# A change to a kernel

A Trainium2 kernel in Tile for eight cores. Each change is traced through the code before it is run; then its result is given, and at the end why.

## The inputs

From the reference program:

~~~python
D_MODEL = 1024
BATCH = 1
SEQ = 512
DEPTH = 1
MIX = D_MODEL // 2
GM_CHUNK = 128
GM_GROUPS = 4
GM_GW = MIX // GM_GROUPS
CONV_WIDTH = 4
LRU_BLOCKS = 8
LRU_BW = MIX // LRU_BLOCKS
LRU_C = 8.0
N_HEADS = 8
HEAD_DIM = MIX // N_HEADS
N_KV = 2
HPG = N_HEADS // N_KV
CMP_LEN = 32
CMP_STRIDE = 16
SLC_LEN = 64
SLC_TOPN = 8
WIN = 512
Q_BLOCK = 128
NSA_Q = N_HEADS * HEAD_DIM
NSA_KV = N_KV * HEAD_DIM
POOL_WINDOWS = (2, 4, 8, 16)
POOL_GROUPS = len(POOL_WINDOWS)
POOL_GW = MIX // POOL_GROUPS
N_BRANCH = 4
N_GROUPS = 4
EXPERTS_PER_GROUP = 4
N_EXPERTS = N_GROUPS * EXPERTS_PER_GROUP
EXPERT_TOPK = 2
D_EXPERT = D_MODEL // 2
EPS = 1e-6
NEG_INF = -1e30
FORCE_SCORE = 1e6
IN_SPLITS = (MIX, MIX, MIX, MIX, NSA_Q, 6 * NSA_KV, 3 * N_HEADS, MIX, N_BRANCH * D_MODEL)
N_IN = sum(IN_SPLITS)
kernel_name = 'hybrid_gated_mixers_hier_moe'
_gather_bg = jax.vmap(jax.vmap(_gather_blocks))
~~~

The reference program's inputs, by name, type and shape, before any split over the cores:

~~~text
x: bfloat16 [1, 512, 1024]
norm1_g: bfloat16 [1, 1024]
w_in: bfloat16 [1, 1024, 7960]
gm_norm_g: bfloat16 [1, 512]
gm_ws: bfloat16 [1, 4, 128, 128]
gm_b: bfloat16 [1, 4, 128]
conv_w: bfloat16 [1, 4, 512]
conv_b: bfloat16 [1, 512]
lru_wa: bfloat16 [1, 8, 64, 64]
lru_ba: bfloat16 [1, 512]
lru_wx: bfloat16 [1, 8, 64, 64]
lru_bx: bfloat16 [1, 512]
lru_lambda: bfloat16 [1, 512]
cmp_pe: bfloat16 [1, 2, 32, 64]
cmp_w1: bfloat16 [1, 2, 2, 2048, 64]
cmp_w2: bfloat16 [1, 2, 2, 64, 64]
pool_w: bfloat16 [1, 4, 128, 128]
pool_scale: bfloat16 [1, 512]
w_branch: bfloat16 [1, 4, 512, 1024]
w_out: bfloat16 [1, 1024, 1024]
norm2_g: bfloat16 [1, 1024]
router_w_group: bfloat16 [1, 1024, 4]
router_b_group: bfloat16 [1, 4]
router_w_expert: bfloat16 [1, 1024, 16]
router_b_expert: bfloat16 [1, 16]
moe_w_gate: bfloat16 [1, 16, 1024, 512]
moe_w_up: bfloat16 [1, 16, 1024, 512]
moe_w_down: bfloat16 [1, 16, 512, 1024]
final_norm_g: bfloat16 [1024]
~~~

## The kernel

This version passes the check below. Parts that the changes do not touch are left out, as marked.

~~~python
import ml_dtypes
import numpy as np
import concourse.bass as bass
from concourse import mybir
from concourse.libnrt import PhysicalAddress, get_dma_mask_from_physical, logical_to_physical_core_id
BF = mybir.dt.bfloat16
F16 = mybir.dt.float16
F32 = mybir.dt.float32
ACT = mybir.ActivationFunctionType
ALU = mybir.AluOpType
X = mybir.AxisListType.X
ALL = ("core_a", "core_b", "hbm")
QUAD = ("core_a", "core_b")
GROUPS = [list(range(8))]
EPS = 1e-6
NEG = -1e30
OFF = 1000.0
def input_shard_spec():
    return {
        "x": (None, ALL, None),
        "gm_norm_g": (None, ALL),
        "gm_ws": (None, QUAD, None, None),
# ... lines 23 to 36 left out
def const_tables():
# ... lines 38 to 43 left out
    before = (i[:, None] < i[None, :]).astype(np.float32)
# ... lines 45 to 48 left out
    pair = (i[:, None] % 64 == i[None, :] % 64).astype(np.float32)
    valid = (t[:, :, 0] >= 31).astype(np.float32)
    quad = (i[:, None] // 4 == i[None, :] // 4).astype(np.float32)
    cf = np.concatenate([pair, valid, quad], 1)
    pools = []
    for w in (2, 4, 8, 16):
# ... lines 55 to 66 left out
def kernel(tc, ins, outs):
    nc = tc.nc
    V, A, P, G, S = nc.vector, nc.scalar, nc.tensor, nc.gpsimd, nc.sync
    ins = {k: v[:] for k, v in ins.items()}
    out = outs[0]
    tb, th, tf, tp = const_tables()
    t_cb = nc.inline_tensor(tb, name="const_bf16")
    t_ch = nc.inline_tensor(th, name="const_f16")
    t_cf = nc.inline_tensor(tf, name="const_f32")
    t_cp = nc.inline_tensor(tp, name="const_pool")
    ET = mybir.EngineType
    SYNC = mybir.DependencyInfo(mybir.DependencyClass.Sync, mybir.DependencyReason.DATA)
# ... lines 79 to 81 left out
    ):
        def st(name, shape, dt, tag=None):
            return sb.tile(shape, dt, name=name, tag=tag or name)
        pending, issued = [], []
        def queue(dst, src):
            pending.append((dst, src))
        def pump(n, after=None, depth=800):
            for _ in range(min(n, len(pending))):
                dst, src = pending.pop(0)
                size = 1
                for d in dst.shape:
                    size *= d
                d = S.dma_start(out=dst, in_=src)
                if after is not None:
                    tc.add_manual_dep(d.ins, after.ins.name, SYNC, reason="pace the weight loads")
                ahead = size / 512
                for kb, prev in reversed(issued):
                    ahead += kb
                    if ahead > depth:
                        tc.add_manual_dep(d.ins, prev.ins.name, SYNC, reason="pace the weight loads")
                        break
                issued.append((size / 512, d))
        psp = tc.psum_pool(name="ps", bufs=1)
        psp_pool = psp.__enter__()
        def pt_(tag, shape, dt=F32):
            return psp_pool.tile(shape, dt, name="ps" + tag, tag=tag, bufs={"s": 4, "t": 1, "o": 1, "b": 2}[tag])
# ... lines 108 to 115 left out
        before, ones, upto = cb[:, 384:512], cb[:, 512:640], cb[:, 640:768]
        idh, iota = ch[:, 0:128], ch[:, 128:256]
        pair, valid, quad = cf[:, 0:128], cf[:, 128:132], cf[:, 132:260]
        perm = st("perm", [128, 2, 2, 128], F32)
        hc = st("hc", [128, 5], F32)
# ... lines 121 to 124 left out
        nhalf, epsc, epsu = hc[:, 0:1], hc[:, 1:2], hc[:, 4:5]
        A.activation(out=hc[:, 3:4], in_=hc[:, 2:3], func=ACT.Sqrt)
        A.dma_start(out=cf[:], in_=t_cf[:, :])
        def gain(name, src, eng):
            g = st(name, [128, 512], BF)
            for h in range(2):
                eng.dma_start(
                    out=g[64 * h : 64 * h + 64], in_=src[:, 512 * h : 512 * h + 512].to_broadcast([64, 512])
                )
            return g
        g1 = gain("g1", ins["norm1_g"], A)
        A.dma_start(out=ch[:], in_=t_ch[:, :])
        hi = slice(64, 128)
        rec = st("rec", [128, 515], F16)
        hid = st("hid", [128, 32], F16)
        vcD = st("vcD", [128, 4, 64], F16)
        prm = st("prm", [10, 128], BF)
        G.memset(rec[hi, 0:3], 0.0)
        G.memset(hid[:, 31:32], 0.0)
        G.memset(prm[:], 0.0)
        G.memset(vcD[:], 0.0)
        G.memset(perm[:], 0.0)
        w1 = st("w1", [128, 32, 128], BF)
# ... lines 148 to 155 left out
        def wload(dst, base, var, n):
            queue(dst, win[:, :, bass.ds(var + base, n)])
# ... lines 158 to 171 left out
        wload(wM[:, :, 320:323], 3328, S.snap(pid * 3), 3)
        queue(wax[hi, 0], ins["lru_wa"][0, 0])
        queue(wax[hi, 1], ins["lru_wx"][0, 0])
        n_tok = len(pending)
        queue(ws[:], ins["gm_ws"][0, 0])
# ... lines 177 to 187 left out
        gb = st("gb", [64, 128], BF)
        queue(gb[:], ins["gm_b"][0].to_broadcast([64, 128]))
        wload(wT[:, :, 0, 0], 0, c64, 64)
        wload(wT[:, :, 0, 1], 1024, c64, 64)
# ... lines 192 to 199 left out
        for h in range(2):
            queue(g2[64 * h : 64 * h + 64], ins["norm2_g"][:, 512 * h : 512 * h + 512].to_broadcast([64, 512]))
        for c in range(4):
            queue(g3[c:128:4], ins["final_norm_g"].unsqueeze(0)[:, 256 * c : 256 * c + 256].to_broadcast([32, 256]))
        wr = st("wr", [128, 8, 20], BF)
        queue(wr[:, :, 0:4], ins["router_w_group"][0].rearrange("(k p) g -> p k g", p=128))
        queue(wr[:, :, 4:20], ins["router_w_expert"][0].rearrange("(k p) g -> p k g", p=128))
        br = st("br", [64, 20], BF)
        queue(br[:, 0:4], ins["router_b_group"].to_broadcast([64, 4]))
        queue(br[:, 4:20], ins["router_b_expert"].to_broadcast([64, 16]))
        wo = st("wo", [128, 8, 1024], BF)
        wov = ins["w_out"][0].rearrange("(k p) d -> p k d", p=128)
# ... lines 212 to 224 left out
        for e in range(2):
            v = ins["moe_w_down"][0, ev[e]].rearrange("o (k p) f -> p (o k) f", p=128)
            for k in range(4):
                queue(wd[:, e, k : k + 1], v[:, k : k + 1])
        def rms(srcs, tag, tot, scale=1.0, hidden=None, up=1.0, pairs=pair):
            sq = st("sq" + tag, [128, 512], F32, "sq")
            ss = st("ss" + tag, [128, len(srcs)], F32)
            w = srcs[0].shape[1]
            for j, src in enumerate(srcs):
                A.activation(
                    out=sq[:, w * j : w * j + w], in_=src, func=ACT.Square, scale=scale, accum_out=ss[:, j : j + 1]
                )
            for j in range(len(srcs)):
# ... lines 238 to 240 left out
            rs = st("rs" + tag, [128, 2], F32)
            A.activation(out=rs[:, 0:1], in_=tot[:], func=ACT.Sqrt, scale=1.0 / 1024 / up**2, bias=epsc if up == 1.0 else epsu)
            V.reciprocal(rs[:, 1:2], rs[:, 0:1])
            return rs[:, 1:2]
        hn = st("hn", [128, 512], F16)
# ... lines 246 to 253 left out
        A.dma_start(out=prm[0:4, 64:128], in_=ins["conv_w"][0])
        A.dma_start(out=prm[8:9, 0:64], in_=ins["gm_norm_g"])
        A.dma_start(out=prm[9:10, 0:64], in_=ins["pool_scale"])
        A.activation(out=hc[:, 3:4], in_=hc[:, 2:3], func=ACT.Softplus)
        ready = V.tensor_copy(
            out=hT[:].rearrange("p (h k) t -> p k h t", h=2), in_=hp[:].rearrange("p k (h t) -> p k h t", h=2)
        )
        H = st("H", [128, 8, 8, 64], F16)
# ... lines 262 to 278 left out
        pump(n_tok, after=ready)
        def proj(j, p=None, ks=range(8)):
            p = p or pt_("b", [128, 512])
            for k in ks:
                P.matmul(p[:], wT[:, k, j].rearrange("p a b -> p (a b)"), Hk[k], start=k == 0, stop=k == 7)
            return p
        pC = proj(2, ks=range(4))
        pB = proj(1, ks=range(4))
        proj(2, pC, range(4, 8))
        mine = st("kv", [128, 512], F16)
        halves = [
            V.tensor_copy(out=mine[:, 0:256], in_=pC[:, 0:256]),
            A.copy(out=mine[:, 256:512], in_=pC[:, 256:512]),
        ]
        for arm in tc.SwitchCoreId([ET.Pool]):
            rank = arm.logical % 8
            chip = [logical_to_physical_core_id(arm.logical - rank + r, arm.node_id_4) for r in range(8)]
            group = chip[rank // 4 * 4 : rank // 4 * 4 + 4]
            if rank % 4 < 3:
                for to in group:
                    at = PhysicalAddress.from_phys(to, node_id=arm.node_id_4)
                    cc.remote_dma(
                        shared[rank % 4][:], mine[:], remote_sem=cc.sems[2 + rank % 4], pid=at.pnc, routing_id=at.rid,
                        dma_engine_mask=get_dma_mask_from_physical(chip[rank], to),
                    )
            for k in range(3):
                cc.wait_inc(
                    cc.sems[2 + k], get_dma_mask_from_physical(group[k], chip[rank]).bit_count(),
                    acquire=[shared[k][:]],
                )
        exchange.__exit__(None, None, None)
        pump(n_mix - n_tok, after=halves[0])
        prp = pt_("s", [128, 10], BF)
        P.transpose(prp[:], prm[:], idb[0:10, 0:10])
        lf = st("lf", [128, 10], F32)
        V.tensor_copy(out=lf[:], in_=prp[:])
        lb = st("lb", [128, 5], F32)
        A.activation(out=lb[hi, 2:3], in_=lf[hi, 7:8], func=ACT.Softplus, scale=-1.0)
        A.activation(out=hc[:, 3:4], in_=hc[:, 2:3], func=ACT.Exp)
        cw = st("cw", [128, 4, 64], BF)
        V.tensor_tensor(
            cw[hi], idb[hi, 64:128].unsqueeze(1).to_broadcast([64, 4, 64]),
            lf[hi, 0:4].unsqueeze(2).to_broadcast([64, 4, 64]), ALU.mult,
        )
        gmn, psc = lf[0:64, 8:9], lf[0:64, 9:10]
        proj(1, pB, range(4, 8))
        qT = st("qT", [128, 512], F16)
        V.tensor_copy(out=rec[hi, 3:515], in_=pB[hi])
        A.mul(qT[0:64], pB[0:64], 0.125)
        V.tensor_scalar(lb[hi, 0:2], lf[hi, 5:7], 0.5, None, ALU.mult)
        V.tensor_scalar(lb[hi, 3:4], lb[hi, 2:3], -4.0, None, ALU.mult)
        V.tensor_scalar(lb[hi, 4:5], lb[hi, 2:3], 4.0, None, ALU.mult)
        V.tensor_copy(out=qT[64:128], in_=qT[0:64])
        yT = pt_("o", [64, 512])
        nmx = st("nmx", [128, 4, 2], F32)
        rsum = st("rsum", [128, 4, 3], F32)
        coef = st("coef", [128, 4, 3], F32)
        gt = st("gt", [128, 4, 3], F32)
        M = st("M", [128, 4, 324], F16)
        sS, pr, pT = {}, {}, {}
        def scores(i):
            n = 128 * (i + 1)
            sS[i] = [pt_("s", [128, 512]) for a in range(2)]
            for a in range(2):
                lo = slice(64 * a, 64 * a + 64)
                P.matmul(
                    sS[i][a][:, 0:n], qT[lo, 128 * i : n], kT[lo, 0:n], start=True, stop=False, skip_group_check=True
                )
            for a in range(2):
                P.matmul(sS[i][a][:, n - 128 : n], idb, dmask, start=False, stop=True, skip_group_check=True)
            for a in range(2):
                V.tensor_reduce(nmx[:, i, a : a + 1], sS[i][a][:, 0:n], X, ALU.max, negate=True)
        def expo(i):
            n = 128 * (i + 1)
            pr[i] = [sb.tile([128, 512], F16, name="pr%d" % a, bufs=2) for a in range(2)]
            for a in range(2):
                A.activation(
                    out=pr[i][a][:, 0:n], in_=sS[i][a][:, 0:n], func=ACT.Exp, bias=nmx[:, i, a : a + 1],
                    accum_out=rsum[:, i, 1 + a : 2 + a],
                )
        def gates():
            A.activation(out=gt[:], in_=M[:, :, 320:323], func=ACT.Tanh, scale=0.5)
        def weigh(i):
            n = 128 * (i + 1)
            V.reciprocal(coef[:, i, 1:3], rsum[:, i, 1:3])
            V.scalar_tensor_tensor(coef[:, i, 1:3], gt[:, i, 1:3], 1.0, coef[:, i, 1:3], ALU.add, ALU.mult)
            for a in range(2):
                V.tensor_scalar(pr[i][a][:, 0:n], pr[i][a][:, 0:n], coef[:, i, 1 + a : 2 + a], None, ALU.mult)
        def flip(i, eng):
            tp = pt_("t", [128, 2, 4, 128], F16)
            for a in range(2):
                for j in range(i + 1):
                    P.transpose(tp[:, a, j], pr[i][a][:, 128 * j : 128 * j + 128], idh)
            pT[i] = sb.tile([128, 2, 4, 128], F16, name="pT", bufs=2)
            (A.copy if eng is A else V.tensor_copy)(out=pT[i][:, :, 0 : i + 1], in_=tp[:, :, 0 : i + 1])
        P.matmul(yT[:], vcD[:, 0], Hk[0], start=True, stop=False, skip_group_check=True)
        def pv(i):
            for a in range(2):
                for j in range(i + 1):
                    P.matmul(
                        yT[:, 128 * i : 128 * i + 128], M[:, j, 64 * a : 64 * a + 64], pT[i][:, a, j],
                        start=False, stop=False, skip_group_check=True,
                    )
        def tokens(i, eng):
            p = pt_("s", [128, 195])
            for k in range(8):
                P.matmul(p[:], Hk[k][:, 128 * i : 128 * i + 128], wM[:, k, 128:323], start=k == 0, stop=k == 7)
            (A.copy if eng is A else V.tensor_copy)(out=M[:, i, 128:323], in_=p[:])
        tg = [st("tg%d" % n, [128, 512], F16) for n in range(4)]
        gate_ps = {}
        def branch_gate(n, tag="b", act=True):
            p = pt_(tag, [128, 512])
            for k in range(8):
                P.matmul(p[:], wmg[:, k, n], Hk[k], start=k == 0, stop=k == 7)
            gate_ps[n] = p
            if act:
                gate_tanh(n)
        def gate_tanh(n):
            A.activation(out=tg[n][:], in_=gate_ps[n][:], func=ACT.Tanh, scale=0.5)
        tokens(0, V)
        tokens(1, V)
        xcp = pt_("b", [128, 512])
        for k in range(4):
            P.matmul(xcp[hi], cw[hi, k], rec[hi, k : k + 512], start=k == 0, stop=k == 3)
        xc = st("xc", [128, 512], F16)
        A.activation(out=xc[hi], in_=xcp[hi], func=ACT.Identity, bias=lf[hi, 4:5])
        tokens(2, V)
        tokens(3, V)
        scores(0)
        rp, ip = pt_("b", [128, 512]), pt_("b", [128, 512])
        P.matmul(rp[hi], wax[hi, 0], xc[hi], start=True, stop=True)
        P.matmul(ip[hi], wax[hi, 1], xc[hi], start=True, stop=True)
        scores(1)
        tr, ti = st("tr", [128, 512], F32), st("ti", [128, 512], F32)
        gates()
        expo(0)
        A.activation(out=tr[hi], in_=rp[hi], func=ACT.Tanh, bias=lb[hi, 0:1], scale=0.5)
        tp = pt_("t", [128, 4, 128], F16)
        for j in range(4):
            P.transpose(tp[:, j], vT[:, 128 * j : 128 * j + 128], idh)
        weigh(0)
        V.tensor_copy(out=M[:, :, 0:128], in_=tp[:])
        la, lt = st("la", [128, 512], F32), st("lt", [128, 512], F32)
        expo(1)
        A.activation(out=ti[hi], in_=ip[hi], func=ACT.Tanh, bias=lb[hi, 1:2], scale=0.5)
        branch_gate(3, act=False)
        scores(2)
        flip(0, V)
        weigh(1)
        A.activation(out=la[hi], in_=tr[hi], func=ACT.Exp, bias=lb[hi, 3:4], scale=lb[hi, 3:4])
        A.activation(out=lt[hi], in_=tr[hi], func=ACT.Tanh, bias=lb[hi, 4:5], scale=lb[hi, 4:5])
        a2 = st("a2", [128, 512], F32)
        G.tensor_tensor(a2[hi], la[hi], la[hi], ALU.mult)
        G.tensor_tensor(a2[hi], a2[hi], lt[hi], ALU.mult)
        G.tensor_tensor(a2[hi], a2[hi], lt[hi], ALU.add)
        expo(2)
        scores(3)
        kc = st("kc", [128, 2, 32, 16], F16)
        cTv = cT[:].rearrange("p (n l) -> p n l", l=16)
        pep = pt_("s", [128, 32], BF)
        P.transpose(pep[:], per[:].rearrange("l c d -> l (c d)"), idb[0:32, 0:32])
        V.tensor_copy(out=kc[:, 0, 0:31], in_=cTv[:, 0:31])
        V.tensor_copy(out=kc[:, 1, 0:31], in_=cTv[:, 1:32])
        V.tensor_copy(out=kc[:, :, 31], in_=pep[:].rearrange("p (j l) -> p j l", j=2))
        flip(1, V)
        expo(3)
        pv(0)
        hq = pt_("s", [128, 512])
        for l in range(32):
            P.matmul(hq[:, 0:32], w1[:, l], kc[:, l // 16, :, l % 16], start=l == 0, stop=l == 31)
        weigh(2)
        gate_tanh(3)
        branch_gate(1)
        flip(2, V)
        pv(1)
        weigh(3)
        V.scalar_tensor_tensor(ti[hi], ti[hi], 1.0, xc[hi], ALU.add, ALU.mult)
        wsp = pt_("s", [128, 128], BF)
        P.transpose(wsp[:], ws[:], idb)
        wsT = st("wsT", [128, 128], BF)
        V.tensor_tensor(wsT[:], wsp[:], upto, ALU.mult)
        for x in range(2):
            for c in range(2):
                G.tensor_copy(
                    out=perm[:, x, c].rearrange("k (t h c) -> k h t c", h=2, c=2)[:, :, :, c],
                    in_=idh.rearrange("k (h x t) -> k h x t", h=2, x=2)[:, :, x],
                )
        pv(2)
        flip(3, V)
        A.activation(out=a2[hi], in_=a2[hi], func=ACT.Sqrt)
        pA = proj(0)
        hb = st("hb", [128, 1], F32)
        V.tensor_copy(out=hb[:], in_=hq[:, 31:32])
        A.activation(out=hid[:, 0:31], in_=hq[:, 0:31], func=ACT.Gelu_apprx_tanh, bias=hb[:])
        vg = st("vg", [128, 4, 64], F16)
        A.activation(out=vg[:], in_=M[:, :, 128:192], func=ACT.Gelu_apprx_tanh)
        pdp = pt_("b", [128, 512])
        for i in range(4):
            sl = slice(128 * i, 128 * i + 128)
            xd = M[:, i, 192:320]
            P.matmul(pdp[:, sl], xd, pband[:, 0:128] if i == 0 else pband[:, 128:256], start=True, stop=i == 0)
            if i:
                P.matmul(pdp[:, sl], M[:, i - 1, 192:320], pband[:, 256:384], start=False, stop=True)
        kcp = pt_("s", [128, 512])
        P.matmul(kcp[0:64, 0:32], w2[0:64], hid[0:64], start=True, stop=True)
        kcT = st("kcT", [64, 32], F16)
        hid4 = st("hid4", [128, 4, 32], F16)
        V.tensor_copy(out=hid4[64:128], in_=hid[64:128].unsqueeze(1).to_broadcast([64, 4, 32]))
        V.tensor_copy(out=kcT[:], in_=kcp[0:64, 0:32])
        vcp = pt_("s", [128, 64])
        P.matmul(vcp[:], hid4[64:128].rearrange("p a b -> p (a b)"), w2[64:128], start=True, stop=True)
        vsq = st("vsq", [128, 4, 64], F32)
        vss = st("vss", [128, 4], F32)
        V.tensor_tensor(vsq[:], vg[:], vg[:], ALU.mult)
        V.tensor_reduce(vss[:], vsq[:], X, ALU.add)
        vsa = st("vsa", [128, 8, 4], F32)
        vr = st("vr", [128, 4], F32)
        with tc.collective(replica_groups=GROUPS, shared_outs=[vsa[:]], sems=1) as cc:
            inc = cc.remote_dma_broadcast_einops(vsa[:], vss[:], remote_sem=cc.sems[0], repeat="R p f -> S p R f")
            cc.wait_inc(cc.sems[0], inc, acquire=[vsa[:]])
        V.scalar_tensor_tensor(ti[hi], a2[hi], 0.5, ti[hi], ALU.mult, ALU.mult)
        pd = st("pd", [128, 512], F16)
        V.tensor_copy(out=pd[:], in_=pdp[:])
        ug = st("ug", [128, 512], F16)
        A.activation(out=ug[:], in_=pA[:], func=ACT.Gelu_apprx_tanh)
        scp = pt_("s", [128, 4, 32])
        P.matmul(scp[:].rearrange("p i n -> p (i n)"), idb, cmask, start=True, stop=False, skip_group_check=True)
        for i in range(4):
            P.matmul(
                scp[:, i], qT[0:64, 128 * i : 128 * i + 128], kcT[:], start=False, stop=i == 3, skip_group_check=True
            )
        pv(3)
        cmx = st("cmx", [128, 4], F32)
        V.tensor_reduce(cmx[:], scp[:], X, ALU.max)
        csb = st("csb", [128, 4, 32], F32)
        V.tensor_tensor(csb[:], scp[:], cmx[:].unsqueeze(2).to_broadcast([128, 4, 32]), ALU.subtract)
        ydp = pt_("s", [64, 512])
        P.matmul(ydp[:], pw[:], pd[:], start=True, stop=True)
        yd = st("yd", [64, 512], F16)
        cpr = st("cpr", [128, 4, 32], F16)
        A.activation(out=cpr[:], in_=csb[:], func=ACT.Exp)
        A.mul(yd[:], ydp[:], psc)
        branch_gate(2)
        branch_gate(0)
        hs = st("hs", [128, 512], F32)
        V.tensor_tensor_scan(hs[hi], la[hi], ti[hi], 0.0, ALU.mult, ALU.add)
        for i in range(4):
            V.tensor_copy(out=vcD[32 * i : 32 * i + 32, i], in_=vcp[32 * i : 32 * i + 32])
        V.tensor_reduce(vr[:], vsa[:].rearrange("p r i -> p i r"), X, ALU.add)
        V.tensor_scalar(vr[:], vr[:], 1.0 / 512, EPS, ALU.mult, ALU.add)
        G.tensor_tensor(vr[:], vr[:], nhalf.to_broadcast([128, 4]), ALU.pow)
        yab = st("yab", [128, 512], F16)
        V.tensor_tensor(yab[hi], ug[hi], hs[hi], ALU.mult)
        V.tensor_reduce(rsum[:, :, 0], cpr[:], X, ALU.add)
        V.reciprocal(coef[:, :, 0], rsum[:, :, 0])
        V.scalar_tensor_tensor(coef[:, :, 0], gt[:, :, 0], 1.0, coef[:, :, 0], ALU.add, ALU.mult)
        V.tensor_tensor(coef[:, :, 0], coef[:, :, 0], valid, ALU.mult)
        V.tensor_tensor(cpr[:], cpr[:], coef[:, :, 0:1].to_broadcast([128, 4, 32]), ALU.mult)
        vn = st("vn", [128, 4, 64], F16)
        V.tensor_tensor(vn[:], vg[:], vr[:].unsqueeze(2).to_broadcast([128, 4, 64]), ALU.mult)
        cptp = pt_("s", [128, 128], F16)
        P.transpose(cptp[:], cpr[:].rearrange("p i n -> p (i n)"), idh)
        cpt = st("cpt", [128, 128], F16)
        V.tensor_copy(out=cpt[:], in_=cptp[:])
        for i in range(4):
            P.matmul(
                yT[:, 128 * i : 128 * i + 128], vcD[:, i], cpt[:], start=False, stop=True, skip_group_check=True
            )
        yc = st("yc", [64, 512], F16)
        V.tensor_scalar(yc[:], yT[:], 0.5, None, ALU.mult)
        acc = st("acc", [128, 512], F32)
        mrg = st("mrg", [128, 8, 64], F16)
        last = []
        def branch(n, tag, first=False, final=False):
            p = pt_(tag, [128, 512])
            for q in range(4):
                P.matmul(p[:], wb[:, n, q], Y[n][:, q], start=q == 0, stop=q == 3)
            if first:
                V.scalar_tensor_tensor(acc[:], tg[n][:], 1.0, p[:], ALU.add, ALU.mult)
            else:
                prod = sb.tile([128, 512], F32, name="prod", bufs=2)
                V.scalar_tensor_tensor(prod[:], tg[n][:], 1.0, p[:], ALU.add, ALU.mult)
                dst = mrg[:].rearrange("p s t -> p (s t)") if final else acc[:]
                last.append(V.tensor_tensor(dst, acc[:], prod[:], ALU.add))
        pump(n_out)
        Y = [st("Y%d" % n, [128, 4, 512], F16) for n in range(4)]
        with tc.collective(replica_groups=GROUPS, shared_outs=[y[:] for y in Y], sems=4) as cc:
            incs = {}
            def send_y(n, src):
                incs[n] = cc.remote_dma_broadcast_einops(
                    Y[n][:], src, remote_sem=cc.sems[n], repeat="R (p q) f -> S (R p) q f", sizes=dict(q=4)
                )
            send_y(3, yd[:])
            send_y(1, yab[hi])
            send_y(2, yc[:])
            mxp = pt_("s", [64, 512])
            for i in range(4):
                P.matmul(mxp[:, 128 * i : 128 * i + 128], vn[:, i], wsT[:], start=True, stop=True)
            mx = st("mx", [64, 4, 128], F32)
            V.scalar_tensor_tensor(
                mx[:], mxp[:].rearrange("p (i t) -> p i t", i=4), gmn,
                gb[:].unsqueeze(1).to_broadcast([64, 4, 128]), ALU.mult, ALU.add,
            )
            mixed = V.tensor_tensor(yab[0:64], mx[:].rearrange("p i t -> p (i t)"), ug[0:64], ALU.mult)
            send_y(0, yab[0:64])
            for n in (3, 1, 2, 0):
                cc.wait_inc(cc.sems[n], incs[n], acquire=[Y[n][:]])
        pump(6, after=mixed)
        branch(3, "b", first=True)
        branch(1, "b")
        branch(2, "s")
        branch(0, "b", final=True)
        A.activation(out=hc[:, 3:4], in_=hc[:, 2:3], func=ACT.Sqrt)
        psp.__exit__(None, None, None)
        psp = tc.psum_pool(name="ps2", bufs=1, reuse_waits="tile")
        psp_pool = psp.__enter__()
        def ps(shape, dt=F32, tag="b"):
            return psp_pool.tile(shape, dt, name="ps" + tag, tag=tag, bufs={"b": 6, "m": 2}[tag])
        def keep_warm(n):
            w = ps([128, 256])
            for _ in range(n):
                P.matmul(w[:], idh, ch[:], start=True, stop=True)
        MT = st("MT", [128, 8, 64], F16)
        with tc.collective(replica_groups=GROUPS, shared_outs=[MT[:]], sems=1) as cc:
            inc = cc.remote_dma_broadcast_einops(MT[:], mrg[:], remote_sem=cc.sems[0], rearrange="R p S f -> S p R f")
            cc.wait_inc(cc.sems[0], inc, acquire=[MT[:]])
        keep_warm(14)
        po = ps([128, 512])
        for h in range(2):
            r = slice(64 * h, 64 * h + 64)
            for rep in range(2):
                P.matmul(po[r], idb[r, r], x_sb[r], start=rep == 0, stop=False, skip_group_check=True)
        for k in range(8):
            for h in range(2):
                P.matmul(
                    po[64 * h : 64 * h + 64], MT[:, k], wo[:, k, 512 * h : 512 * h + 512],
                    start=False, stop=k == 7, skip_group_check=True,
                )
        pump(4, after=last[-1])
        hg = st("hg", [128, 512], F16)
        rs2 = rms([po[:]], "2", ps([128, 1]), 0.5, hidden=lambda: V.scalar_tensor_tensor(hg[:], po[:], 0.5 / 16, g2[:], ALU.mult, ALU.mult), up=16.0)
        h2 = st("h2", [128, 512], F32, "a2")
        A.mul(h2[:], po[:], 0.5)
        A.activation(out=hc[:, 3:4], in_=hc[:, 2:3], func=ACT.Exp)
        tn = st("tn", [128, 512], F16)
        V.tensor_scalar(tn[:], hg[:], rs2, None, ALU.mult)
        T = st("T", [128, 4, 2, 512], F16, "wmg")
        C = st("C", [128, 4, 2], F32)
        taken = st("taken", [128, 4, 16], BF)
        with tc.collective(replica_groups=GROUPS, shared_outs=[T[:], C[:], taken[:]], sems=3) as cc:
            inc = 0
            for h in range(2):
                inc += cc.remote_dma_broadcast_einops(
                    T[:, :, h], tn[64 * h : 64 * h + 64], remote_sem=cc.sems[0],
                    repeat="R (q p) f -> S (R p) q f", sizes=dict(q=4),
                )
            ttp = ps([128, 4, 128], F16)
            for k in range(4):
                P.transpose(ttp[:, k], hg[:, 128 * k : 128 * k + 128], idh)
            tt = st("tt", [128, 4, 2, 64], F16)
            V.tensor_copy(out=tt[:].rearrange("p k h t -> p (k h t)"), in_=ttp[:].rearrange("p k t -> p (k t)"))
            lgp = ps([64, 20])
            keep_warm(3)
            for k in range(8):
                P.matmul(lgp[:], tt[:, k % 4, k // 4], wr[:, k], start=k == 0, stop=k == 7)
            lg = st("lg", [64, 20], F32)
            V.scalar_tensor_tensor(lg[:], lgp[:], rs2[0:64], br[:], ALU.mult, ALU.add)
            r1 = st("r1", [64, 8], F32)
            V.tensor_reduce(r1[:, 0:1], lg[:, 0:4], X, ALU.max, negate=True)
            eg = st("eg", [64, 4], F32)
            A.activation(out=eg[:], in_=lg[:, 0:4], func=ACT.Exp, bias=r1[:, 0:1], accum_out=r1[:, 2:3])
            ngm = st("ngm", [64, 4], F32)
            V.tensor_scalar(ngm[:], lg[:, 0:4], r1[:, 0:1], 0.0, ALU.add, ALU.not_equal)
            em = st("em", [64, 16], F32)
            V.scalar_tensor_tensor(
                em[:].rearrange("p (g e) -> p g e", g=4), ngm[:].unsqueeze(2).to_broadcast([64, 4, 4]), NEG,
                lg[:, 4:20].rearrange("p (g e) -> p g e", g=4), ALU.mult, ALU.add,
            )
            top = st("top", [64, 8], F32)
            V.max(top[:], em[:])
            A.activation(out=r1[:, 4:5], in_=top[:, 0:1], func=ACT.Exp, scale=-1.0, bias=top[:, 1:2])
            cmb = st("cmb", [64, 16], F32)
            cm2 = st("cm2", [64, 16], F32)
            V.tensor_scalar(cmb[:], em[:], top[:, 0:1], None, ALU.is_equal)
            V.tensor_scalar(r1[:, 5:6], r1[:, 4:5], 1.0, r1[:, 2:3], ALU.add, ALU.mult)
            V.tensor_scalar(cm2[:], em[:], top[:, 1:2], r1[:, 4:5], ALU.is_equal, ALU.mult)
            V.reciprocal(r1[:, 6:7], r1[:, 5:6])
            V.tensor_tensor(cmb[:], cmb[:], cm2[:], ALU.add)
            gone = V.tensor_scalar(cmb[:], cmb[:], r1[:, 6:7], None, ALU.mult)
            inc2 = cc.remote_dma_broadcast_einops(
                C[:], cmb[:], remote_sem=cc.sems[1], rearrange="R (q p) (S e) -> S (R p) q e", sizes=dict(q=4, e=2)
            )
            picks = st("picks", [64, 16], BF)
            V.tensor_scalar(picks[:], cmb[:], 0.0, None, ALU.is_gt)
            inc3 = cc.remote_dma_broadcast_einops(
                taken[:], picks[:], remote_sem=cc.sems[2], repeat="R (q p) e -> S (R p) q e", sizes=dict(q=4)
            )
            cc.wait_inc(cc.sems[0], inc, acquire=[T[:]])
            cc.wait_inc(cc.sems[1], inc2, acquire=[C[:]])
            cc.wait_inc(cc.sems[2], inc3, acquire=[taken[:]])
        pump(99, after=gone)
        sums = [ps([128, 256], tag="m") for x in range(2)]
        def to_quarters(src, start, xc):
            for x, c in xc:
                P.matmul(
                    sums[x][:], perm[:, x, c], src[:, 256 * c : 256 * c + 256],
                    start=start and c == 0, stop=False, skip_group_check=True,
                )
        to_quarters(h2, True, [(0, 0), (0, 1), (1, 0), (1, 1)])
        keep_warm(6)
        msk = st("msk", [128, 4, 2], BF)
        V.tensor_scalar(msk[:], C[:], 0.0, None, ALU.is_gt)
        cw16 = st("cw16", [128, 4, 2], F16)
        pos = ps([128, 4, 2])
        P.matmul(
            pos[:].rearrange("p q e -> p (q e)"), before, msk[:].rearrange("p q e -> p (q e)"),
            start=True, stop=False, skip_group_check=True,
        )
        for j in range(3):
            P.matmul(
                pos[:, j + 1 : 4], ones, msk[:, j : j + 1].to_broadcast([128, 3 - j, 2]),
                start=False, stop=j == 2, skip_group_check=True,
            )
        keep_warm(3)
        pm = st("pm", [128, 4, 2], F16)
        V.scalar_tensor_tensor(pm[:], msk[:], -OFF, pos[:], ALU.mult, ALU.add)
        sel = st("sel", [128, 4, 2, 128], F16, "la")
        for q in range(4):
            V.tensor_tensor(
                sel[:, q], iota.unsqueeze(1).to_broadcast([128, 2, 128]),
                pm[:, q].unsqueeze(2).to_broadcast([128, 2, 128]), ALU.is_equal,
            )
        V.tensor_copy(out=cw16[:], in_=C[:])
        XT = st("XT", [128, 8, 2, 128], F16, "Y0")
# ... lines 713 to 719 left out
        for k in range(4):
            (V.tensor_copy if k % 2 else A.copy)(out=XT[:, k].rearrange("p e s -> p (e s)"), in_=first[k][:])
        for k2 in range(2, 4):
            p = ps([128, 2, 256])
            for kk in range(2):
                k = 2 * k2 + kk
                for q in range(4):
# ... lines 727 to 729 left out
                    )
            (V.tensor_copy if k2 % 2 else A.copy)(
                out=XT[:, 2 * k2 : 2 * k2 + 2].rearrange("p k e s -> p k (e s)"), in_=p[:]
            )
        selT = st("selT", [128, 2, 4, 128], F16, "tr")
        wsl = st("wsl", [128, 2], F32)
        wsp2 = ps([128, 2])
        for e in range(2):
            p = ps([128, 4, 128], F16)
            for q in range(4):
                P.transpose(p[:, q], sel[:, q, e], idh)
                P.matmul(wsp2[:, e : e + 1], sel[:, q, e], cw16[:, q, e : e + 1], start=q == 0, stop=q == 3)
            (V.tensor_copy if e else A.copy)(out=selT[:, e], in_=p[:])
        V.tensor_scalar(wsl[:], wsp2[:], 0.5, None, ALU.mult)
        cntp = ps([1, 16])
# ... lines 745 to 747 left out
        V.tensor_reduce(cnt[:], cntp[:], X, ALU.max)
        hd = st("hd", [128, 2, 4, 128], BF, "lt")
        o = st("o", [128, 2, 2, 512], BF, "Y1")
        for e in range(2):
# ... lines 752 to 758 left out
            sg = sb.tile([128, 4, 128], F32, name="sg", bufs=2)
            A.activation(out=sg[:], in_=pg[:], func=ACT.Tanh, scale=0.5)
            V.scalar_tensor_tensor(sg[:], sg[:], 1.0, pg[:], ALU.add, ALU.mult)
            V.tensor_tensor(hd[:, e], sg[:], pu[:], ALU.mult)
        for h in range(2):
            for e in range(2):
# ... lines 765 to 769 left out
                else:
                    A.mul(o[:, e, h], p[:], wsl[:, e : e + 1])
        def overflow():
            full = ps([128, 4, 16])
            P.matmul(
                full[:].rearrange("p q e -> p (q e)"), before, taken[:].rearrange("p q e -> p (q e)"),
                start=True, stop=False, skip_group_check=True,
            )
            for j in range(3):
                P.matmul(
                    full[:, j + 1 : 4], ones, taken[:, j : j + 1].to_broadcast([128, 3 - j, 16]),
                    start=False, stop=j == 2, skip_group_check=True,
                )
            late = st("late", [128, 4, 16], BF)
# ... lines 784 to 796 left out
            with tc.For_i(0, 16, 1) as e:
# ... lines 798 to 803 left out
                sg = st("sgo", [64, 512], F32, "sq")
                A.activation(out=sg[:], in_=pg[:], func=ACT.Tanh, scale=0.5)
                V.scalar_tensor_tensor(sg[:], sg[:], 1.0, pg[:], ALU.add, ALU.mult)
                V.tensor_tensor(sg[:], sg[:], pu[:], ALU.mult)
                ho = st("ho", [64, 512], BF, "tg0")
# ... lines 809 to 817 left out
                for h in range(2):
                    for f in range(4):
# ... lines 820 to 822 left out
                        )
                V.tensor_tensor(ex[:], ex[:], p[:], ALU.add)
            to_quarters(ex, False, [(0, 0), (0, 1), (1, 0), (1, 1)])
        lated = nc.dram_tensor("lated", [128, 64], BF)
        most = nc.values_load(cnt[0:1, 0:1], min_val=0, max_val=512)
        O = st("O", [128, 2, 8, 256], BF, "H")
        op = [st("op%d" % x, [128, 2, 4, 256], BF, "Y%d" % (2 + x)) for x in range(2)]
        fg = st("fg", [128, 2, 256], BF)
        F = st("F", [128, 2, 8, 256], BF, "wT")
        with tc.collective(replica_groups=GROUPS, shared_outs=[O[:], F[:]], sems=4) as cc:
            inco = []
            for x in range(2):
                for h in range(2):
                    for q in range(2):
# ... lines 837 to 842 left out
                        if x and h and q:
                            A.copy(out=op[x][:, q, 2], in_=p[:, 0])
                            V.tensor_copy(out=op[x][:, q, 3], in_=p[:, 1])
                        else:
                            (V.tensor_copy if q else A.copy)(out=op[x][:, q, 2 * h : 2 * h + 2], in_=p[:])
                inco.append(
                    sum(
# ... lines 850 to 856 left out
            with tc.If(most > 128):
                overflow()
            A.activation(out=hc[:, 3:4], in_=hc[:, 2:3], func=ACT.Sqrt)
            for x in range(2):
                cc.wait_inc(cc.sems[x], inco[x], acquire=[O[:, x]])
                for r in range(8):
                    P.matmul(sums[x][:], idb, O[:, x, r], start=False, stop=r == 7, skip_group_check=True)
                rs3 = rms([sums[x][:]], "3%d" % x, ps([128, 1]), pairs=quad)
                V.scalar_tensor_tensor(fg[:, x], sums[x][:], rs3, g3[:], ALU.mult, ALU.mult)
# ... lines 866 to 884 left out
~~~

## The check

Each version is built for the chip and then run in the instruction-level simulator with its race detector on. The run must end, and the outputs must be finite and agree with the reference within bounds. A version can fail by a data race, a semaphore race, a deadlock, NaN or inf, wrong values, a read of memory that it has not written, or a refusal by the build. The simulator fills memory that was never written with NaN and refuses most reads of bytes that still belong to an earlier tile. Tile gives a tile its slot at its first write; tiles of one tag take their slots in the order in which the code first writes them, while other ready work may be reordered; a deadlock over slots is found when the kernel is built.

## Change 1, to the kernel above

~~~diff
--- before.py
+++ after.py
@@ -402,37 +402,36 @@
             P.matmul(xcp[hi], cw[hi, k], rec[hi, k : k + 512], start=k == 0, stop=k == 3)
         xc = st("xc", [128, 512], F16)
         A.activation(out=xc[hi], in_=xcp[hi], func=ACT.Identity, bias=lf[hi, 4:5])
-        tokens(2, V)
-        tokens(3, V)
         scores(0)
         rp, ip = pt_("b", [128, 512]), pt_("b", [128, 512])
         P.matmul(rp[hi], wax[hi, 0], xc[hi], start=True, stop=True)
         P.matmul(ip[hi], wax[hi, 1], xc[hi], start=True, stop=True)
         scores(1)
         tr, ti = st("tr", [128, 512], F32), st("ti", [128, 512], F32)
-        gates()
         expo(0)
         A.activation(out=tr[hi], in_=rp[hi], func=ACT.Tanh, bias=lb[hi, 0:1], scale=0.5)
+        tokens(2, V)
         tp = pt_("t", [128, 4, 128], F16)
         for j in range(4):
             P.transpose(tp[:, j], vT[:, 128 * j : 128 * j + 128], idh)
+        V.tensor_copy(out=M[:, :, 0:128], in_=tp[:])
+        tokens(3, V)
+        la, lt = st("la", [128, 512], F32), st("lt", [128, 512], F32)
+        A.activation(out=la[hi], in_=tr[hi], func=ACT.Exp, bias=lb[hi, 3:4], scale=lb[hi, 3:4])
+        expo(1)
+        gates()
         weigh(0)
-        V.tensor_copy(out=M[:, :, 0:128], in_=tp[:])
-        la, lt = st("la", [128, 512], F32), st("lt", [128, 512], F32)
-        expo(1)
+        scores(2)
+        A.activation(out=lt[hi], in_=tr[hi], func=ACT.Tanh, bias=lb[hi, 4:5], scale=lb[hi, 4:5])
         A.activation(out=ti[hi], in_=ip[hi], func=ACT.Tanh, bias=lb[hi, 1:2], scale=0.5)
-        branch_gate(3, act=False)
-        scores(2)
-        flip(0, V)
-        weigh(1)
-        A.activation(out=la[hi], in_=tr[hi], func=ACT.Exp, bias=lb[hi, 3:4], scale=lb[hi, 3:4])
-        A.activation(out=lt[hi], in_=tr[hi], func=ACT.Tanh, bias=lb[hi, 4:5], scale=lb[hi, 4:5])
         a2 = st("a2", [128, 512], F32)
         G.tensor_tensor(a2[hi], la[hi], la[hi], ALU.mult)
-        G.tensor_tensor(a2[hi], a2[hi], lt[hi], ALU.mult)
-        G.tensor_tensor(a2[hi], a2[hi], lt[hi], ALU.add)
+        flip(0, V)
+        branch_gate(3, act=False)
+        weigh(1)
         expo(2)
         scores(3)
+        V.scalar_tensor_tensor(a2[hi], a2[hi], 1.0, lt[hi], ALU.add, ALU.mult)
         kc = st("kc", [128, 2, 32, 16], F16)
         cTv = cT[:].rearrange("p (n l) -> p n l", l=16)
         pep = pt_("s", [128, 32], BF)
@@ -448,11 +447,11 @@
             P.matmul(hq[:, 0:32], w1[:, l], kc[:, l // 16, :, l % 16], start=l == 0, stop=l == 31)
         weigh(2)
         gate_tanh(3)
-        branch_gate(1)
         flip(2, V)
         pv(1)
+        pA = proj(0)
         weigh(3)
-        V.scalar_tensor_tensor(ti[hi], ti[hi], 1.0, xc[hi], ALU.add, ALU.mult)
+        G.scalar_tensor_tensor(ti[hi], ti[hi], 1.0, xc[hi], ALU.add, ALU.mult)
         wsp = pt_("s", [128, 128], BF)
         P.transpose(wsp[:], ws[:], idb)
         wsT = st("wsT", [128, 128], BF)
@@ -466,7 +465,7 @@
         pv(2)
         flip(3, V)
         A.activation(out=a2[hi], in_=a2[hi], func=ACT.Sqrt)
-        pA = proj(0)
+        G.scalar_tensor_tensor(ti[hi], a2[hi], 0.5, ti[hi], ALU.mult, ALU.mult)
         hb = st("hb", [128, 1], F32)
         V.tensor_copy(out=hb[:], in_=hq[:, 31:32])
         A.activation(out=hid[:, 0:31], in_=hq[:, 0:31], func=ACT.Gelu_apprx_tanh, bias=hb[:])
@@ -496,11 +495,10 @@
         with tc.collective(replica_groups=GROUPS, shared_outs=[vsa[:]], sems=1) as cc:
             inc = cc.remote_dma_broadcast_einops(vsa[:], vss[:], remote_sem=cc.sems[0], repeat="R p f -> S p R f")
             cc.wait_inc(cc.sems[0], inc, acquire=[vsa[:]])
-        V.scalar_tensor_tensor(ti[hi], a2[hi], 0.5, ti[hi], ALU.mult, ALU.mult)
-        pd = st("pd", [128, 512], F16)
-        V.tensor_copy(out=pd[:], in_=pdp[:])
         ug = st("ug", [128, 512], F16)
         A.activation(out=ug[:], in_=pA[:], func=ACT.Gelu_apprx_tanh)
+        pd = st("pd", [128, 512], F16)
+        A.copy(out=pd[:], in_=pdp[:])
         scp = pt_("s", [128, 4, 32])
         P.matmul(scp[:].rearrange("p i n -> p (i n)"), idb, cmask, start=True, stop=False, skip_group_check=True)
         for i in range(4):
@@ -518,34 +516,34 @@
         cpr = st("cpr", [128, 4, 32], F16)
         A.activation(out=cpr[:], in_=csb[:], func=ACT.Exp)
         A.mul(yd[:], ydp[:], psc)
+        for i in range(4):
+            A.copy(out=vcD[32 * i : 32 * i + 32, i], in_=vcp[32 * i : 32 * i + 32])
+        branch_gate(1)
         branch_gate(2)
-        branch_gate(0)
         hs = st("hs", [128, 512], F32)
         V.tensor_tensor_scan(hs[hi], la[hi], ti[hi], 0.0, ALU.mult, ALU.add)
-        for i in range(4):
-            V.tensor_copy(out=vcD[32 * i : 32 * i + 32, i], in_=vcp[32 * i : 32 * i + 32])
+        V.tensor_reduce(rsum[:, :, 0], cpr[:], X, ALU.add)
+        V.reciprocal(coef[:, :, 0], rsum[:, :, 0])
+        V.scalar_tensor_tensor(coef[:, :, 0], gt[:, :, 0], 1.0, coef[:, :, 0], ALU.add, ALU.mult)
+        V.tensor_tensor(coef[:, :, 0], coef[:, :, 0], valid, ALU.mult)
+        V.tensor_tensor(cpr[:], cpr[:], coef[:, :, 0:1].to_broadcast([128, 4, 32]), ALU.mult)
         V.tensor_reduce(vr[:], vsa[:].rearrange("p r i -> p i r"), X, ALU.add)
         V.tensor_scalar(vr[:], vr[:], 1.0 / 512, EPS, ALU.mult, ALU.add)
         G.tensor_tensor(vr[:], vr[:], nhalf.to_broadcast([128, 4]), ALU.pow)
         yab = st("yab", [128, 512], F16)
         V.tensor_tensor(yab[hi], ug[hi], hs[hi], ALU.mult)
-        V.tensor_reduce(rsum[:, :, 0], cpr[:], X, ALU.add)
-        V.reciprocal(coef[:, :, 0], rsum[:, :, 0])
-        V.scalar_tensor_tensor(coef[:, :, 0], gt[:, :, 0], 1.0, coef[:, :, 0], ALU.add, ALU.mult)
-        V.tensor_tensor(coef[:, :, 0], coef[:, :, 0], valid, ALU.mult)
-        V.tensor_tensor(cpr[:], cpr[:], coef[:, :, 0:1].to_broadcast([128, 4, 32]), ALU.mult)
-        vn = st("vn", [128, 4, 64], F16)
-        V.tensor_tensor(vn[:], vg[:], vr[:].unsqueeze(2).to_broadcast([128, 4, 64]), ALU.mult)
         cptp = pt_("s", [128, 128], F16)
         P.transpose(cptp[:], cpr[:].rearrange("p i n -> p (i n)"), idh)
         cpt = st("cpt", [128, 128], F16)
         V.tensor_copy(out=cpt[:], in_=cptp[:])
+        vn = st("vn", [128, 4, 64], F16)
+        V.tensor_tensor(vn[:], vg[:], vr[:].unsqueeze(2).to_broadcast([128, 4, 64]), ALU.mult)
         for i in range(4):
             P.matmul(
                 yT[:, 128 * i : 128 * i + 128], vcD[:, i], cpt[:], start=False, stop=True, skip_group_check=True
             )
         yc = st("yc", [64, 512], F16)
-        V.tensor_scalar(yc[:], yT[:], 0.5, None, ALU.mult)
+        A.mul(yc[:], yT[:], 0.5)
         acc = st("acc", [128, 512], F32)
         mrg = st("mrg", [128, 8, 64], F16)
         last = []
@@ -584,6 +582,7 @@
             for n in (3, 1, 2, 0):
                 cc.wait_inc(cc.sems[n], incs[n], acquire=[Y[n][:]])
         pump(6, after=mixed)
+        branch_gate(0, "s")
         branch(3, "b", first=True)
         branch(1, "b")
         branch(2, "s")
~~~

### Trace

1. The hunks in the diff's order.
 - Hunk 1: `tokens(2, V)` and `tokens(3, V)` move after `expo(0)` and the `tr` activation; `gates()` and `weigh(0)` follow `expo(1)`; `la`, `lt`, `ti` and `scores(2)` are reordered; `branch_gate(3, act=False)` follows `flip(0, V)`; a VectorE `scalar_tensor_tensor` replaces two GpSimd operations on `a2`. Tags "s", "b", "t".
 - Hunk 2: `branch_gate(1)` leaves, `pA = proj(0)` enters (tag "b"), and the first `ti` update goes to GpSimd.
 - Hunk 3: the second `ti` update goes to GpSimd, right after the Sqrt.
 - Hunk 4: `pd` is copied by ScalarE, after `ug`.
 - Hunk 5: ScalarE copies `vcp` into `vcD`; `branch_gate(1)` and `branch_gate(2)` run here; the `coef` work and `vn` are reordered, and `yc` goes to ScalarE.
 - Hunk 6: `branch_gate(0, "s")` after `pump(6, after=mixed)`.

2. Tag "s" has 4 slots. The order of first writes is now t0, t1, s0a, s0b, s1a, s1b, t2, t3, s2a, s2b, s3a, s3b, pep, hq, wsp, kcp, vcp, scp, ydp, cptp, mxp, gate 0, branch 2. Can an early one wait on a reader that stands behind it?
 - s1a and s1b take the slots of t0 and t1, freed by VectorE copies written earlier. t2 needs s0a or s0b, whose last reader is `expo(0)`, now written before `tokens(2, V)`. t3 takes the other, or t2's slot after its copy.
 - s2a and s2b can use the slots of t2 and t3 after their copies, or those of s1a and s1b after `expo(1)`. All of these precede `scores(2)`.
 - s3a and s3b use the two slots that s2 does not hold. pep comes after `expo(2)`, and hq after `expo(3)`.
 - At scp the live tiles can be hq, kcp and vcp; hq is read by `hb` and `hid`, and kcp by `kcT`, all before scp. At ydp, vcp and scp are live and two slots are free. cptp follows the readers of vcp, scp and ydp.
 No cycle appears here.

3. Tag "b" has 2 slots: pC, pB, xcp, rp, ip, gate 3, pA, pdp, gate 1, gate 2, branch 3, branch 1, branch 0. Does the earlier `proj(0)` hold a bank too long?
 - rp and ip need pB's and xcp's readers: `rec`, `qT` and `xc`, written above.
 - Gate 3 needs rp or ip freed. The `tr` and `ti` activations both precede it now.
 - pA takes the second slot. Gate 3 is freed by `gate_tanh(3)`, before pA. pdp takes the remaining slot.
 - Gate 1 needs pA or pdp: `ug` reads pA, and `A.copy(out=pd[:], in_=pdp[:])` reads pdp. Both stand before the new `branch_gate(1)`. Had `branch_gate(1)` stayed between pA and pdp, its own tanh would still have freed a slot.
 The "b" chain closes.

4. Tag "t" has one slot. The `vT` transposes fill `tp`, and the copy to `M[:, :, 0:128]` directly follows. `flip(0, V)` comes later and reads `pr[0]` after `weigh(0)`. `pr` has two buffers per name: `expo(2)` takes over pr[0], whose last reader is flip(0), before it; `expo(3)` stands after `flip(1, V)`. `pT` has two: flip(2) follows `pv(0)`, flip(3) follows `pv(1)`.

5. Does `gates()` read unwritten columns of `M`? It reads `M[:, :, 320:323]` for i = 0 to 3. `tokens(i)` writes `M[:, i, 128:323]`; tokens 0, 1, 2 and 3 are all written before the new `gates()`. `weigh(0)` follows it, so `gt` is written. `pv(0)` needs `M[:, 0, 0:128]`, written earlier still.

6. The `a2` arithmetic. Before: a2 = la², then a2·lt, then + lt, which is (la² + 1)·lt. After: `(a2 + 1.0) * lt` in one instruction. It is written after `G.tensor_tensor(a2[hi], la[hi], la[hi], ALU.mult)` and after the `lt` activation, and before the Sqrt. Tile places the GpSimd to VectorE wait. Both operands start at partition 64, so the quadrant hazard that the Trainium skill gives for VectorE does not arise. The values are the same up to rounding.

7. The `ti` updates on GpSimd. First: (ti + 1)·xc, with ti fp32 and xc fp16 in SBUF. Second: (a2·0.5)·ti, written after the Sqrt. Order on ti: activation, G, G, then the scan. GpSimd may not touch PSUM, and neither operand is there. Does GpSimd accept this opcode? The Trainium skill's GPSIMD page lists elementwise work as legal but slow and names `tensor_tensor`; it does not say whether `scalar_tensor_tensor` is taken. Before the change the kernel spelled (la² + 1)·lt as two GpSimd `tensor_tensor` calls, a weak sign either way. This remains open as a risk of a build refusal.
 The two GpSimd instructions cover partitions 64 to 127 each time, so each core reads its own share; the dependency is tracked by Tile in any case.

8. Does the GpSimd queue close a cycle with the `vsa` exchange? The second `ti` update waits for the Sqrt, which waits for `a2` from VectorE, which waits for `la` and `lt`. None of these waits for the exchange, whose own code comes later. No cycle.

9. ScalarE into `vcD`: `A.copy(out=vcD[32 * i : 32 * i + 32, i], in_=vcp[...])` reads PSUM partitions 32i to 32i+31 and writes the same partitions in SBUF, starts 0, 32, 64 and 96. The earlier matmul `P.matmul(yT[:], vcD[:, 0], Hk[0], start=True...)` reads zeros and stands before the copy, so Tile orders the overwrite after it. The final `yT` matmuls follow all four copies. The GpSimd memset fills the rest.

10. `yc` on ScalarE: `A.mul(yc[:], yT[:], 0.5)` is PSUM [64, 512] to fp16 SBUF, the same scaling. `pd` by ScalarE is a plain conversion to fp16, before `ydp` reads it.

11. The `coef` chain: `rsum[:, :, 0]` comes from `cpr` after its Exp; `gt` and `valid` are ready; `cpr` is scaled before the transpose. `vn` now follows `cpt`, after the `pow` on `vr` and before the `mxp` matmuls. Each read keeps its writer.

12. `branch_gate(0, "s")`: is `wmg` still alive? The printed tile that takes tag "wmg" is `T`, created after the mixer output. Gate 0 reads `wmg` before that first write. Its "s" slot [128, 512] fp32 is one 2 KiB bank and is available after earlier readers; `tg[0]` is written before `branch(0, "b", final=True)` reads it, and `ho` with tag "tg0" comes much later. TensorE and ScalarE are not the engines that hold the Y waits, and `mixed` does not depend on gate 0. No new wait cycle.

13. Weighing: slot orders, dependencies and arithmetic all close. The riskiest new access is the GpSimd `scalar_tensor_tensor` on `ti`: its data is closed by the Sqrt line and by operands that lie in SBUF, while acceptance of the opcode rests on nothing printed against it. The riskiest bank is pA's, closed by `ug` and the `pd` copy before gate 1. A pass is forecast, with a build refusal as the main alternative.

Verdict before the run: it passes the check (chance of passing: 73 in 100).

### Result

The version was refused by the build.

~~~text
ValueError: I-3571: Engine Pool is invalid for TensorScalarPtr instruction. Must be DVE. A scalar_tensor_tensor runs only on the Vector engine (DVE), and the compiler refuses the program. Use nc.vector.scalar_tensor_tensor
~~~

## Trying a fix

Step 7 left open whether GpSimd takes this opcode; I-3571 answers no: TensorScalarPtr on Engine Pool must be DVE. The change put both `ti` updates there, the (ti + 1)·xc line and the a2·0.5·ti line after the Sqrt. Both need VectorE, as every other printed `scalar_tensor_tensor` has it.

~~~diff
--- before.py
+++ after.py
@@ -452,5 +452,5 @@
         pA = proj(0)
         weigh(3)
-        G.scalar_tensor_tensor(ti[hi], ti[hi], 1.0, xc[hi], ALU.add, ALU.mult)
+        V.scalar_tensor_tensor(ti[hi], ti[hi], 1.0, xc[hi], ALU.add, ALU.mult)
         wsp = pt_("s", [128, 128], BF)
         P.transpose(wsp[:], ws[:], idb)
@@ -466,5 +466,5 @@
         flip(3, V)
         A.activation(out=a2[hi], in_=a2[hi], func=ACT.Sqrt)
-        G.scalar_tensor_tensor(ti[hi], a2[hi], 0.5, ti[hi], ALU.mult, ALU.mult)
+        V.scalar_tensor_tensor(ti[hi], a2[hi], 0.5, ti[hi], ALU.mult, ALU.mult)
         hb = st("hb", [128, 1], F32)
         V.tensor_copy(out=hb[:], in_=hq[:, 31:32])
~~~

No `scalar_tensor_tensor` is left on GpSimd in the printed code. Both updates keep their operands, arithmetic and new places, and all operands start at partition 64. The second makes VectorE wait for the Sqrt, whose input `a2` VectorE produces earlier, so no cycle arises. The main remaining risk is a slot deadlock or a race from the reordering, hidden until now by the refusal; the "s" and "b" orders close on a recount. Chance of passing: 86 in 100.

The patched version passed the check.

The run confirms that the build accepts the patched version and that the slot orders and data flow hold in the check; the patched version was not run on a chip. The patch cures the fault for the check; the only order it adds beyond the data's own is that of VectorE's queue, in which both updates now stand. It gives up one part of the change, the two `ti` updates on GpSimd. Only the second update has a new place, right after the Sqrt, and the patch keeps it. The first never moved, so the try is wrong to give it a new place: the change altered only its engine, and the patch restores that line. The printed code shows no other place to mend.

## Why change 1 failed

The rule that decides the case comes from the message: a `scalar_tensor_tensor` is an instruction of the Vector engine alone. Operands that lie in SBUF, and a dependency that Tile tracks, do not make up for an engine that lacks the instruction. Before the change both `ti` lines were issued on `V`, which protected them. The new line on `a2` is on `V` too and is not concerned.

On a chip. The build refuses this version, so no program exists and nothing reaches a chip.

The trace in hindsight. Step 7 went wrong. It asked "Does GpSimd accept this opcode?", left it as "a risk of a build refusal", and step 13 let it count for a pass because "nothing printed" stood against it. That treated silence as permission. The kernel before the change gave evidence: each printed `scalar_tensor_tensor` was on `V`, and GpSimd work of the same shape was spelled with plain `G.tensor_tensor`, as the replaced pair on `a2` shows. Step 7 saw that spelling and called it "a weak sign either way"; it pointed to refusal.

Step 2 leaves out `prp`, which takes tag "s" before t0 and is freed by the copy into `lf`. The order after it does not change, and s1a and s1b can still take the slots of t0 and t1.

Step 3 says "Had `branch_gate(1)` stayed between pA and pdp". It never stood there: its old place is before `flip(2, V)`, ahead of pA.

Step 12 is false where it says that TensorE does not hold the Y waits. `cc.wait_inc` holds no engine by itself; the later reads of `Y[n]` wait for the count, and those are the TensorE matmuls in `branch`. Gate 0 adds no cycle because it is written before them and reads no Y. The patched version passed, so no second fault was hidden from the check.

To carry over. When a change moves an instruction to GpSimd, check that this opcode is accepted on Pool before its data flow; `scalar_tensor_tensor` is Vector only, and moving it back to `V` where it stands keeps the rest of the reordering.
